# A change to a kernel

A Trainium2 kernel in Tile. Each change is traced through the code before it is run; then its result is given, and at the end why.

## The inputs

From the reference program:

~~~python
D_MODEL = 1024
BATCH = 1
SEQ = 512
DEPTH = 2
GRID_W = 64
CTX_LEN = 256
HEAD_DIM = 64
BRANCH_W = 256
N_BRANCH = 4
A_Q_HEADS = 4
A_KV_HEADS = 2
D_Q_HEADS = 4
D_KV_HEADS = 2
FNET_GROUPS = 4
SGU_GROUPS = 4
GROUP_W = 64
CHUNK = 128
Q_BLOCK = 128
WINDOW = 128
ROPE_BASE = 10000.0
EPS = 1e-6
KV_W = 128
IN_SIZES = (BRANCH_W, KV_W, KV_W, BRANCH_W,
            BRANCH_W, KV_W, KV_W, BRANCH_W,
            BRANCH_W, BRANCH_W,
            BRANCH_W, BRANCH_W, BRANCH_W)
IN_W = 9 * BRANCH_W + 4 * KV_W
kernel_name = "hybrid_prefix_dit_block"
_drawn_inputs = setup_inputs
def setup_inputs(seed: int = 0) -> dict:
    key = jax.random.key(seed)
    ks = jax.random.split(key, 24)
    f32 = jnp.float32
    nrm = lambda k, shape, s: jax.random.normal(k, shape, f32) * s
    return {
        'x': nrm(ks[0], (BATCH, SEQ, D_MODEL), 1.0),
        'c': nrm(ks[1], (BATCH, D_MODEL), 1.0),
        'ctx': nrm(ks[2], (BATCH, CTX_LEN, D_MODEL), 1.0),
        'c_ctx': nrm(ks[3], (D_MODEL,), 1.0),
        'norm_w': 1.0 + nrm(ks[4], (DEPTH, D_MODEL), 0.02),
        'w_ada': nrm(ks[5], (DEPTH, D_MODEL, 3 * D_MODEL), 0.5 * D_MODEL ** -0.5),
        'b_ada': nrm(ks[6], (DEPTH, 3 * D_MODEL), 0.02),
        'w_in': nrm(ks[7], (DEPTH, D_MODEL, IN_W), D_MODEL ** -0.5),
        'qn_a': 1.0 + nrm(ks[8], (DEPTH, HEAD_DIM), 0.02),
        'kn_a': 1.0 + nrm(ks[9], (DEPTH, HEAD_DIM), 0.02),
        'qn_d': 1.0 + nrm(ks[10], (DEPTH, HEAD_DIM), 0.02),
        'kn_d': 1.0 + nrm(ks[11], (DEPTH, HEAD_DIM), 0.02),
        'sink_d': nrm(ks[12], (DEPTH, D_Q_HEADS), 0.5),
        'w_fnet': nrm(ks[13], (DEPTH, FNET_GROUPS, GROUP_W, GROUP_W), GROUP_W ** -0.5),
        'w_sp': nrm(ks[14], (DEPTH, SGU_GROUPS, CHUNK, CHUNK), CHUNK ** -0.5),
        'b_sp': 1.0 + nrm(ks[15], (DEPTH, SGU_GROUPS, CHUNK), 0.02),
        'w_br': nrm(ks[16], (DEPTH, N_BRANCH, BRANCH_W, D_MODEL), BRANCH_W ** -0.5),
        'w_merge': nrm(ks[17], (DEPTH, D_MODEL, N_BRANCH * D_MODEL), D_MODEL ** -0.5),
        'b_merge': nrm(ks[18], (DEPTH, N_BRANCH * D_MODEL), 0.02),
        'w_out': nrm(ks[19], (DEPTH, D_MODEL, D_MODEL), D_MODEL ** -0.5),
    }
def setup_inputs(seed=0):
    import zlib
    import numpy as np
    out = dict(_drawn_inputs(seed))
    spreads = {}
    factors = {'ctx': 5.779,
     'norm_w': 8.0,
     'b_ada': 3.632,
     'qn_a': 8.0,
     'kn_a': 8.0,
     'qn_d': 8.0,
     'kn_d': 8.0,
     'sink_d': 8.0,
     'b_sp': 8.0,
     'b_merge': 8.0}
    for name, (base, spread) in spreads.items():
        noise = np.random.default_rng([zlib.crc32(name.encode()), seed]).standard_normal(out[name].shape)
        drawn = base * np.exp(spread * noise) if base else spread * noise
        out[name] = jnp.asarray(drawn.astype(out[name].dtype))
    for name, factor in factors.items():
        out[name] = (out[name] * factor).astype(out[name].dtype)
    return out
~~~

## The kernel

This version passes the check below. Parts that the changes do not touch are left out, as marked.

~~~python
import numpy as np
import concourse.bass as bass
from concourse import mybir
dt = mybir.dt
F32 = dt.float32
F32R = dt.float32r
BF16 = dt.bfloat16
AF = mybir.ActivationFunctionType
ALU = mybir.AluOpType
AX = mybir.AxisListType
P = 128
D = 1024
KT = 8
NL = 512
NC = 256
NT = NL + NC
DEPTH = 2
EPS = 1e-6
NEG = -1.0e30
(B_K1, B_K2, B_QA1, B_QA2, B_V0, B_V1, B_QD1, B_QD2, B_AZ, B_DZ, B_CV0, B_CV1,
 B_CU, B_CZ, B_BF, B_BZ) = (0, 1, 2, 3, 4, 5, 6, 7, 8, 10, 12, 13, 14, 16, 18, 20)
NBLK = 22
R_A, R_D, R_B, R_C = 0, 1, 2, 3
S_BADA, S_NORM, S_BM, S_QK, S_SINK, S_N = 0, 24, 32, 64, 70, 74
C_COS, C_SIN, C_ID, C_BONE, C_CC, C_SC, C_N = (0, 512, 1024, 1152, 1280, 1408, 1536)
def hybrid_trunk(tc, xt, cv, win, wm, wo, wada, sm, bsp, wsp, wfn, kc, kmask, dfl, dfc, out):
    nc = tc.nc
    V = nc.vector
    A = nc.scalar
    G = nc.gpsimd
    T = nc.tensor
    from contextlib import ExitStack
    with ExitStack() as es:
        def pool(name, bufs, space=bass.MemoryType.SB):
            return es.enter_context(tc.tile_pool(name=name, bufs=bufs, space=space))
        pc = pool("const", 1)
        ph = pool("h", 16)
        pk = pool("k", 10)
        pq = pool("q", 4)
        pm = pool("m", 8)
        pz = pool("z", 4)
        py = pool("yb", 8)
        ps = pool("sc", 5)
        pw = pool("w", 3)
        pg = pool("small", 8)
        pp = pool("psum", 4, bass.MemoryType.PSUM)
        pps = pool("psum_s", 1, bass.MemoryType.PSUM)
        ppt = pool("psum_t", 2, bass.MemoryType.PSUM)
        pd = pool("dram", 1, bass.MemoryType.DRAM)
        def mm_tile(n, name):
            t = pp.tile([P, 512], F32, name=name, tag="mm")
            return t[:, :n]
        def sc(name, n=NT, dtype=F32):
            t = ps.tile([P, NT], dtype, name=name, tag="sc")
            return t[:, :n] if n != NT else t
        def mt(name, dtype=F32):
            return pm.tile([P, NT], dtype, name=name, tag="m")
        def small(name, n=1):
            t = pg.tile([P, 8], F32, name=name, tag="small")
            return t[:, :n]
        k = pc.tile([P, C_N], F32, name="kconst")
        nc.scalar.dma_start(k, kc)
        cos, sin = k[:, C_COS:C_COS + NL], k[:, C_SIN:C_SIN + NL]
        ident = k[:, C_ID:C_ID + P]
        bone = k[:, C_BONE:C_BONE + P]
        kb = pc.tile([P, 3 * P], BF16, name="kbf")
# ... lines 67 to 71 left out
        ones = pc.tile([P, P], F32, name="ones")
# ... lines 73 to 75 left out
        craw = pc.tile([P, KT, 2], F32, name="craw")
        nc.scalar.dma_start(craw, cv)
        cth = pc.tile([P, KT, 2], F32, name="cth")
        A.activation(cth, craw, AF.Tanh, scale=0.5)
        V.tensor_scalar(cth, cth, 0.5, 0.5, op0=ALU.mult, op1=ALU.add)
        cpad = pc.tile([P, KT, 32], F32, name="cpad")
        V.memset(cpad, 0.0)
        V.tensor_mul(cpad[:, :, 0:2], cth, craw)
        x2d = pd.tile([P, KT, NT], F32, name="x2d")
        cnt = [0]
        def wsplit(src, n, name):
            raw = pw.tile([P, 640], F32, name=f"wr_{name}", tag="wraw", bufs=2)
            nc.sync.dma_start(raw[:, :n], src)
            hi = pw.tile([P, 640], F32R, name=f"wh_{name}", tag="whi")
            lo = pw.tile([P, 640], F32R, name=f"wl_{name}", tag="wlo", bufs=2)
            A.copy(hi[:, :n], raw[:, :n])
            cnt[0] += 1
            eng = V if cnt[0] % 2 else G
            eng.tensor_sub(lo[:, :n], raw[:, :n], hi[:, :n].bitcast(F32))
            return hi, lo
        def mm3(ps_l, ps_c, wh, wl, xh, xl, first, last):
            for dst, c0, c1 in ((ps_l, 0, NL), (ps_c, NL, NT)):
                if dst is None:
                    continue
                T.matmul(dst, wh, xh[:, c0:c1], start=first, stop=False)
                T.matmul(dst, wh, xl[:, c0:c1], start=False, stop=False)
            for dst, c0, c1 in ((ps_l, 0, NL), (ps_c, NL, NT)):
                if dst is None:
                    continue
                T.matmul(dst, wl, xh[:, c0:c1], start=False, stop=last)
        def split(full, w, n0=0, hname="", pl=None, eng=None):
            hi, lo = pl(hname + "h"), pl(hname + "l")
            A.copy(hi[:, n0:w], full[:, n0:w])
            (eng or G).tensor_sub(lo[:, n0:w], full[:, n0:w], hi[:, n0:w].bitcast(F32))
            return hi, lo
        def rsqrt(dst, src_ps, n, scale, tmp):
            for pst, c0, c1 in src_ps:
                V.tensor_scalar(tmp[:, c0:c1], pst, scale, EPS, op0=ALU.mult, op1=ALU.add)
            c0, c1 = src_ps[0][1], src_ps[-1][2]
            A.activation(dst[:, c0:c1], tmp[:, c0:c1], AF.Abs_reciprocal_sqrt)
            return c0, c1
        def newton(y, v, t, c0, c1):
            A.activation(t[:, c0:c1], y[:, c0:c1], AF.Square)
            V.scalar_tensor_tensor(out=t[:, c0:c1], in0=t[:, c0:c1], scalar=-0.5,
                                   in1=v[:, c0:c1], op0=ALU.mult, op1=ALU.mult)
            V.scalar_tensor_tensor(out=y[:, c0:c1], in0=t[:, c0:c1], scalar=1.5,
                                   in1=y[:, c0:c1], op0=ALU.add, op1=ALU.mult)
        xin = None
        for l in range(DEPTH):
            last = l == DEPTH - 1
            W = NT if not last else NL
            smt = pc.tile([P, S_N], F32, name=f"sm{l}")
            nc.scalar.dma_start(smt, sm[l])
            bmh = pc.tile([P, 32], F32, name=f"bmh{l}")
            V.tensor_scalar(bmh, smt[:, S_BM:S_BM + 32], 0.5, None, op0=ALU.mult)
            nsink = pc.tile([P, 4], F32, name=f"ns{l}")
            V.tensor_scalar(nsink, smt[:, S_SINK:S_SINK + 4], -1.0, None, op0=ALU.mult)
            mod = pc.tile([P, 24, 2], F32, name=f"mod{l}")
            def ada(jb):
                acc = mm_tile(512, f"ada{l}_{jb}")
                for kk in range(KT):
                    w = pw.tile([P, 640], F32, name=f"aw{l}_{jb}_{kk}", tag="wraw", bufs=2)
                    nc.sync.dma_start(w[:, :512], wada[l, jb, kk])
                    g = 32 * (kk % 4)
                    T.matmul(acc[g:g + 32, :], cpad[:, kk, :], w[:, :512],
                             start=(kk < 4), stop=(kk >= 4), tile_position=(0, g))
                asb = sc(f"asb{l}_{jb}", 512)
                V.tensor_copy(asb, acc)
                tp = ppt.tile([P, 512], F32, name=f"atp{l}_{jb}", tag="t")
                for i in range(4):
                    T.transpose(tp[:, i * P:(i + 1) * P], asb[:, i * P:(i + 1) * P], ident)
                red = small(f"ared{l}_{jb}", 8)
                V.tensor_reduce(out=red.rearrange("p (i v) -> p i v", v=2),
                                in_=tp.rearrange("p (i g c) -> p i c g", g=4, c=32)[:, :, 0:2, :],
                                op=ALU.add, axis=AX.X)
                V.tensor_tensor(out=mod[:, 4 * jb:4 * jb + 4, :],
                                in0=red.rearrange("p (i v) -> p i v", v=2),
                                in1=smt[:, S_BADA + 4 * jb:S_BADA + 4 * jb + 4].unsqueeze(2).to_broadcast([P, 4, 2]),
                                op=ALU.add)
            amul = pc.tile([P, KT, 2], F32, name=f"amul{l}")
            def mk_a(h):
                s = slice(4 * h, 4 * h + 4)
                V.scalar_tensor_tensor(
                    out=amul[:, s, :], in0=mod[:, 8 + 4 * h:12 + 4 * h, :], scalar=1.0,
                    in1=smt[:, S_NORM + 4 * h:S_NORM + 4 * h + 4].unsqueeze(2).to_broadcast([P, 4, 2]),
                    op0=ALU.add, op1=ALU.mult)
            if l == 0:
# ... lines 163 to 168 left out
            for kk in range(KT):
                if kk == 0:
                    acc = pk.tile([P, NT], F32, name=f"sq{l}_{kk}", tag="k")
# ... lines 172 to 179 left out
            rv = pk.tile([P, NT], F32, name=f"rv{l}", tag="k")
            rr = pk.tile([P, NT], F32, name=f"rr{l}", tag="k")
            rt = pk.tile([P, NT], F32, name=f"rt{l}", tag="k")
            c0, c1 = rsqrt(rr, [(nl_ps, 0, NL), (nc_ps, NL, NT)], NT, 1.0 / D, rv)
            newton(rr, rv, rt, c0, c1)
            hh, hl = [], []
            for half in range(2):
                if l == 0:
                    ada(half)
                    ada(2 + half)
                else:
                    ada(half)
                    ada(2 + half)
                mk_a(half)
                for kk in range(4 * half, 4 * half + 4):
                    t = sc(f"hx{l}_{kk}")
                    V.tensor_mul(t, xin[kk], rr)
                    hi = ph.tile([P, NT], F32R, name=f"hh{l}_{kk}", tag="h")
                    lo = ph.tile([P, NT], F32R, name=f"hl{l}_{kk}", tag="h")
# ... lines 199 to 204 left out
                    hl.append(lo)
            def proj(b, name, ctx=True, lat=True):
                pl_ = mm_tile(NL, f"pl_{name}{l}") if lat else None
                pcx = mm_tile(NC, f"pc_{name}{l}") if ctx else None
                for half in range(2):
                    wh, wl = wsplit(win[l, b, :, half * 512:half * 512 + 512], 512, f"{name}{l}_{half}")
                    for i in range(4):
                        kk = half * 4 + i
                        mm3(pl_, pcx, wh[:, i * P:(i + 1) * P], wl[:, i * P:(i + 1) * P],
                            hh[kk], hl[kk], kk == 0, kk == KT - 1)
                r = []
                if lat:
                    r.append((pl_, 0, NL))
                if ctx:
                    r.append((pcx, NL, NT))
                return r
            def vproj(b0, name, ntok):
                accs = [pp.tile([P, 2, 256], F32, name=f"v_{name}{l}_{i}", tag="mm")
# ... lines 223 to 239 left out
            def rope(p1, p2, col, name, rope_lat=True):
                c0, c1 = p1[0][1], p1[-1][2]
                cs = slice(c0, c1)
                s1, s2 = mt(f"s1{name}"), mt(f"s2{name}")
                t1, t2 = mt(f"t1{name}"), mt(f"t2{name}")
                for (pa, q0, q1), (pb, _, _) in zip(p1, p2):
                    A.activation(t1[:, q0:q1], pa, AF.Copy, scale=smt[:, col:col + 1])
                    A.activation(s1[:, q0:q1], pa, AF.Square)
                    A.activation(t2[:, q0:q1], pb, AF.Copy, scale=smt[:, col + 1:col + 2])
                    A.activation(s2[:, q0:q1], pb, AF.Square)
                G.tensor_add(s1[:, cs], s1[:, cs], s2[:, cs])
                ss = []
                for (_, q0, q1) in p1:
                    st = mm_tile(q1 - q0, f"ss{name}{q0}")
                    T.matmul(st, bone, s1[:, q0:q1], start=True, stop=True)
                    ss.append((st, q0, q1))
                r = mt(f"r{name}")
                rsqrt(r, ss, None, 1.0 / 64, s2)
                newton(r, s2, s1, c0, c1)
                V.tensor_mul(t1[:, cs], t1[:, cs], r[:, cs])
                G.tensor_mul(t2[:, cs], t2[:, cs], r[:, cs])
                L = slice(0, NL)
                V.tensor_mul(s1[:, L], t1[:, L], sin)
                G.tensor_mul(s2[:, L], t2[:, L], sin)
                V.tensor_mul(t1[:, L], t1[:, L], cos)
                V.tensor_mul(r[:, L], t2[:, L], cos)
                V.tensor_sub(t1[:, L], t1[:, L], s2[:, L])
                V.tensor_add(t2[:, L], s1[:, L], r[:, L])
                o = []
                for i, t in enumerate((t1, t2)):
                    hi, lo = mt(f"yh{i}{name}", F32R), sc(f"yl{i}{name}", dtype=F32R)
                    A.copy(hi[:, cs], t[:, cs])
                    V.tensor_sub(lo[:, cs], t[:, cs], hi[:, cs].bitcast(F32))
                    o.append((hi, lo))
                return o, cs
            def stack_q(yy, cs, name):
                tiles = []
                for kv in range(2):
                    qt_ = pq.tile([P, 2, NT], F32R, name=f"qs{name}{kv}", tag="q")
                    for hh_ in range(2):
                        h = 2 * kv + hh_
                        for half in range(2):
                            for part in range(2):
                                nc.sync.dma_start(
                                    qt_[64 * part + 32 * half:64 * part + 32 * half + 32, hh_, cs].bitcast(F32),
                                    yy[half][part][32 * h:32 * h + 32, cs].bitcast(F32))
                    tiles.append(qt_)
                return tiles
            def stack_k(yy, cs, br, name):
                res = []
                for kv in range(2):
                    pair = []
                    for part in range(2):
                        kt_ = pk.tile([P, NT], F32R, name=f"ks{name}{kv}{part}", tag="k")
# ... lines 294 to 306 left out
            KS = [stack_k(yk, csk, 0, "a" + nm), stack_k(yk, csk, 1, "d" + nm)]
# ... lines 308 to 310 left out
            QA = stack_q(yq, csq, "a" + nm)
            va = vproj(B_V0, "v", 6)
            vt = []
            for i in range(2):
                vt.append(pk.tile([P, 3, 256], F32, name=f"vt{l}_{i}", tag="k"))
            for t in range(6):
                A.copy(vt[t // 3][:, t % 3, :], va[t // 2][:, t % 2, :])
            def vtile(t, br, kv):
                return vt[t // 3][:, t % 3, br * P + kv * 64: br * P + kv * 64 + 64]
            def zproj(b, name):
                res = []
                for kk in range(2):
                    z = proj(b + kk, f"{name}{kk}", ctx=not last)
                    th = sc(f"th{name}{kk}{l}")
                    zt = pz.tile([P, NT], F32, name=f"z{name}{kk}{l}", tag="z")
                    for pst, q0, q1 in z:
                        A.activation(th[:, q0:q1], pst, AF.Tanh, scale=0.5)
                        V.scalar_tensor_tensor(out=zt[:, q0:q1], in0=th[:, q0:q1], scalar=1.0,
                                               in1=pst, op0=ALU.add, op1=ALU.mult)
                    res.append(zt)
                return res
            def ytile(nm_):
                return py.tile([P, NT], F32R, name=nm_, tag="yb")
            def finish(o_parts, zt, name):
                f = sc(f"yf{name}")
                for ap, q0, q1 in o_parts:
                    V.scalar_tensor_tensor(out=f[:, q0:q1], in0=ap, scalar=0.5, in1=zt[:, q0:q1],
                                           op0=ALU.mult, op1=ALU.mult)
                return split(f, W, 0, f"yb{name}", ytile)
            def attend(br, kv, QS, zt):
                kp = KS[br][kv]
                o_l = mm_tile(NL, f"ol{br}{kv}{l}")
                o_c = mm_tile(NC, f"oc{br}{kv}{l}") if not last else None
                for qt_ in range(W // P):
                    lat = qt_ < 4
                    pts = []
                    for hh_ in range(2):
                        h = 2 * kv + hh_
                        tagn = f"{br}{h}{qt_}{l}"
                        s = pps.tile([P, 1024], F32, name=f"s{tagn}", tag="s")
                        qap = QS[kv][:, hh_, qt_ * P:(qt_ + 1) * P]
                        if not lat:
                            k0, kts = 512, [4, 5]
                            T.matmul(s[:, 512:768], qap, kp[0][:, NL:NT], start=True, stop=False)
# ... lines 355 to 379 left out
                        mx = small(f"mx{tagn}")
                        V.reduce_max(out=mx, in_=sv, axis=AX.X)
                        ng = small(f"ng{tagn}")
                        if br == 0:
                            V.tensor_scalar(ng, mx, -0.125, None, op0=ALU.mult)
                        else:
                            V.tensor_scalar(ng, mx, -0.125, nsink[:, h:h + 1], op0=ALU.mult, op1=ALU.min)
                        p = sc(f"p{tagn}")
                        sm_ = small(f"su{tagn}")
                        A.activation(p[:, :nk], sv, AF.Exp, bias=ng, scale=0.125, accum_out=sm_)
                        if br == 1:
                            e = small(f"es{tagn}")
                            A.activation(e, smt[:, S_SINK + h:S_SINK + h + 1], AF.Exp, bias=ng)
                            V.tensor_add(sm_, sm_, e)
                        rs = small(f"rs{tagn}")
                        V.reciprocal(rs, sm_)
                        V.tensor_scalar(p[:, :nk], p[:, :nk], rs, None, op0=ALU.mult)
                        pt = sc(f"pt{tagn}")
                        for g0 in range(0, len(kts), 3):
                            g1 = min(len(kts), g0 + 3)
                            tp = ppt.tile([P, 512], F32, name=f"tp{tagn}{g0}", tag="t")
                            for i in range(g0, g1):
                                T.transpose(tp[:, (i - g0) * P:(i - g0 + 1) * P],
                                            p[:, i * P:(i + 1) * P], ident)
                            if g0 == 0:
                                V.tensor_copy(pt[:, g0 * P:g1 * P], tp[:, :(g1 - g0) * P])
                            else:
                                A.copy(pt[:, g0 * P:g1 * P], tp[:, :(g1 - g0) * P])
                        pts.append(pt)
                    dst = o_l[:, qt_ * P:(qt_ + 1) * P] if lat else o_c[:, (qt_ - 4) * P:(qt_ - 3) * P]
                    for i, kt_ in enumerate(kts):
                        for hh_ in range(2):
                            T.matmul(dst[64 * hh_:64 * hh_ + 64, :], vtile(kt_, br, kv),
                                     pts[hh_][:, i * P:(i + 1) * P], start=(i == 0),
                                     stop=(i == len(kts) - 1), tile_position=(0, 64 * hh_))
                parts = [(o_l, 0, NL)]
                if not last:
                    parts.append((o_c, NL, NT))
                return finish(parts, zt, f"{br}{kv}{l}")
            def run_attn(br, QS, z):
                return [attend(br, kv, QS, z[kv]) for kv in range(2)]
            M = [None] * KT
            MH, ML = [None] * KT, [None] * KT
            def merge(r, yb, first, final):
                for j in range(KT):
                    g_l = mm_tile(NL, f"gl{l}{r}{j}")
                    g_c = mm_tile(NC, f"gc{l}{r}{j}") if not last else None
                    y_l = mm_tile(NL, f"yl{l}{r}{j}")
                    y_c = mm_tile(NC, f"yc{l}{r}{j}") if not last else None
                    for half in range(2):
                        wh, wl = wsplit(wm[l, r, j, :, half * 640:half * 640 + 640], 640,
                                        f"m{l}{r}{j}{half}")
                        for i in range(5):
                            kk = half * 5 + i
                            a, b = wh[:, i * P:(i + 1) * P], wl[:, i * P:(i + 1) * P]
                            if kk < KT:
                                mm3(g_l, g_c, a, b, hh[kk], hl[kk], kk == 0, kk == KT - 1)
                            else:
                                mm3(y_l, y_c, a, b, yb[kk - KT][0], yb[kk - KT][1], kk == KT, kk == KT + 1)
                    g = sc(f"g{l}{r}{j}")
                    if first:
                        M[j] = mt(f"M{l}{j}")
                        dst = M[j]
                    else:
                        dst = g
                    segs = [(g_l, y_l, 0, NL)] + ([(g_c, y_c, NL, NT)] if not last else [])
                    for gp, yp, q0, q1 in segs:
                        A.activation(g[:, q0:q1], gp, AF.Tanh, scale=0.5,
                                     bias=bmh[:, r * 8 + j:r * 8 + j + 1])
                        V.scalar_tensor_tensor(out=dst[:, q0:q1], in0=g[:, q0:q1], scalar=1.0, in1=yp,
                                               op0=ALU.add, op1=ALU.mult)
                    if not first:
                        (V if final else G).tensor_add(M[j][:, :W], M[j][:, :W], g[:, :W])
                    if final:
                        hi = pk.tile([P, NT], F32R, name=f"MH{l}{j}", tag="k")
                        if j % 2 == 0:
                            mlp = pq.tile([P, 2, NT], F32R, name=f"ML{l}{j}", tag="q")
                        lo = mlp[:, j % 2, :]
                        A.activation(hi[:, :W], M[j][:, :W], AF.Copy, scale=0.5)
                        V.scalar_tensor_tensor(out=lo[:, :W], in0=M[j][:, :W], scalar=0.5,
                                               in1=hi[:, :W].bitcast(F32), op0=ALU.mult, op1=ALU.subtract)
                        MH[j], ML[j] = hi, lo
            az = zproj(B_AZ, "a")
            pq1 = proj(B_QD1, "qd1", ctx=not last)
            pq2 = proj(B_QD2, "qd2", ctx=not last)
            yq, csq = rope(pq1, pq2, S_QK + 2, "qd" + nm)
            QD = stack_q(yq, csq, "d" + nm)
            yb_a = run_attn(0, QA, az)
            dz = zproj(B_DZ, "d")
            yb_d = run_attn(1, QD, dz)
            merge(R_A, yb_a, True, False)
            merge(R_D, yb_d, False, False)
            wspt = sc(f"wsp{l}", 512)
            nc.scalar.dma_start(wspt, wsp[l])
            bspt = sc(f"bsp{l}", 256)
            nc.scalar.dma_start(bspt, bsp[l])
            u = pq.tile([P, 2, NT], F32, name=f"u{l}", tag="q")
            for kk in range(2):
                for pst, q0, q1 in proj(B_CU + kk, f"cu{kk}", ctx=not last):
                    A.activation(u[:, kk, q0:q1], pst, AF.Gelu)
            ntok = W // P
            vps = vproj(B_CV0, "cv", ntok)
            vg = pq.tile([P, 6, 256], F32, name=f"vg{l}", tag="q")
            for t in range(ntok):
                A.activation(vg[:, t, :], vps[t // 2][:, t % 2, :], AF.Gelu)
            cz = zproj(B_CZ, "c")
            yb_c = []
            for kk in range(2):
                sp_l = mm_tile(NL, f"spl{l}{kk}")
                sp_c = mm_tile(NC, f"spc{l}{kk}") if not last else None
                for t in range(ntok):
                    dst = sp_l[:, t * P:(t + 1) * P] if t < 4 else sp_c[:, (t - 4) * P:(t - 3) * P]
# ... lines 492 to 498 left out
                for pst, q0, q1 in segs:
                    nch = (q1 - q0) // P
                    V.tensor_tensor(out=o[:, q0:q1].rearrange("p (m q) -> p m q", q=P),
                                    in0=pst.rearrange("p (m q) -> p m q", q=P),
                                    in1=bspt[:, kk * P:(kk + 1) * P].unsqueeze(1).to_broadcast([P, nch, P]),
                                    op=ALU.add)
                G.tensor_mul(o[:, :W], o[:, :W], u[:, kk, :W])
                yb_c.append(finish([(o[:, :W], 0, W)], cz[kk], f"2{kk}{l}"))
            merge(R_C, yb_c, False, False)
            gcs = []
            for kk in range(2):
                wf = sc(f"wf{l}{kk}", P)
                nc.scalar.dma_start(wf, wfn[l, kk])
                gp = mm_tile(2 * P, f"gcs{l}{kk}")
                T.matmul(gp[:, :P], cc2, wf, start=True, stop=True)
                T.matmul(gp[:, P:], sc2, wf, start=True, stop=True)
                gt = pc.tile([P, 2 * P], F32, name=f"gt{l}{kk}", tag=f"gt{kk}")
                V.tensor_copy(gt, gp)
                gcs.append(gt)
            bf = pq.tile([P, 2, NT], F32, name=f"bf{l}", tag="q")
            for kk in range(2):
                for pst, q0, q1 in proj(B_BF + kk, f"bf{kk}", ctx=not last):
                    A.copy(bf[:, kk, q0:q1], pst)
            bz = zproj(B_BZ, "b")
            ys = []
            for t in range(ntok):
                yp = pp.tile([P, 2, 256], F32, name=f"yp{l}{t}", tag="mm")
                for kk in range(2):
                    T.matmul(yp[:, kk, :], bf[:, kk, t * P:(t + 1) * P], gcs[kk], start=True, stop=True)
                y = pk.tile([P, 2, 256], F32, name=f"ys{l}{t}", tag="k")
                V.tensor_copy(y, yp)
                ys.append(y)
            o_parts = [[], []]
            for tab, t0, nm_, n, q0 in ((dfl, 0, 4, NL, 0), (dfc, 4, 2, NC, NL)):
                if last and t0:
                    continue
                accs = [mm_tile(n, f"df{l}{q0}{kk}") for kk in range(2)]
                for m in range(nm_):
                    for f in range(2):
                        tb = sc(f"tab{l}{q0}{m}{f}", n)
                        nc.scalar.dma_start(tb, tab[m, f])
                        for kk in range(2):
                            T.matmul(accs[kk], ys[t0 + m][:, kk, f * P:(f + 1) * P], tb,
                                     start=(m == 0 and f == 0), stop=(m == nm_ - 1 and f == 1))
                for kk in range(2):
                    o_parts[kk].append((accs[kk], q0, q0 + n))
            yb_b = [finish(o_parts[kk], bz[kk], f"3{kk}{l}") for kk in range(2)]
            ada(4)
            ada(5)
            merge(R_B, yb_b, False, True)
            xnew = []
            for i in range(KT):
                pl_ = mm_tile(NL, f"ow{l}{i}")
                pcx = mm_tile(NC, f"ox{l}{i}") if not last else None
                for half in range(2):
                    wh, wl = wsplit(wo[l, i, :, half * 512:half * 512 + 512], 512, f"o{l}{i}{half}")
# ... lines 555 to 560 left out
                xn = ph.tile([P, NT], F32, name=f"xn{l}{i}", tag="h") if not last else xr
# ... lines 562 to 571 left out
def _shape_constants():
# ... lines 573 to 580 left out
    kc[:, C_COS:C_COS + NL] = np.tile(np.cos(ang), (4, 1))
    kc[:, C_SIN:C_SIN + NL] = np.tile(np.sin(ang), (4, 1))
# ... lines 583 to 588 left out
    th = 2 * np.pi * ((c[:, None] * c[None, :]) % 64) / 64
    kc[:, C_CC:C_CC + P] = np.kron(np.eye(2), np.cos(th))
    kc[:, C_SC:C_SC + P] = np.kron(np.eye(2), np.sin(th))
    def dft(n):
        m = np.arange(n)
        th = 2 * np.pi * ((m[:, None] * m[None, :]) % n) / n
        s = 1.0 / np.sqrt(n * 64.0)
        tab = np.stack([np.cos(th) * s, -np.sin(th) * s], 0)
        return np.ascontiguousarray(tab.reshape(2, n // P, P, n).transpose(1, 0, 2, 3)).astype(f)
    return kc, kmask, dft(NL), dft(NC)
def _layouts(x, c, ctx, c_ctx, norm_w, w_ada, b_ada, w_in, qn_a, kn_a, qn_d, kn_d, sink_d,
             w_fnet, w_sp, b_sp, w_br, w_merge, b_merge, w_out):
    f = np.float32
    L = DEPTH
# ... lines 603 to 606 left out
    d2 = d1 + 16
    def heads(off, n, dims):
        return np.concatenate([off + 64 * h + dims for h in range(n)])
    aq, ak, av, az, dq, dk, dv, dz, bf, bz, cu, cvv, cz = np.cumsum(
# ... lines 611 to 625 left out
    for b, ci in ((B_V0, np.concatenate([av + r, dv + r])), (B_CV0, cvv + np.arange(256))):
        w = w_in[:, :, ci].reshape(L, 2, 4, P, 256).transpose(0, 1, 3, 2, 4)
        win[:, b:b + 2] = w.reshape(L, 2, P, 1024)
    g = w_merge.reshape(L, KT, P, 4, KT, P).transpose(0, 3, 4, 2, 1, 5)
    y = w_br.reshape(L, 4, 2, P, KT, P).transpose(0, 1, 4, 3, 2, 5)
    wm = np.concatenate([g, y], 4).reshape(L, 4, KT, P, 1280)
    wo = w_out.reshape(L, KT, P, KT, P).transpose(0, 3, 2, 1, 4).reshape(L, KT, P, 1024)
    wada = w_ada.reshape(L, KT, P, 6, 512).transpose(0, 3, 1, 2, 4)
    sm = np.zeros((L, P, S_N), f)
    sm[:, :, S_BADA:S_BADA + 24] = b_ada.reshape(L, 24, P).transpose(0, 2, 1)
    sm[:, :, S_NORM:S_NORM + 8] = norm_w.reshape(L, 8, P).transpose(0, 2, 1)
    sm[:, :, S_BM:S_BM + 32] = b_merge.reshape(L, 32, P).transpose(0, 2, 1)
    for i, (w, dd) in enumerate(((qn_a, d1), (qn_a, d2), (qn_d, d1), (qn_d, d2))):
        sm[:, :, S_QK + i] = np.tile(w[:, dd], (1, 4))
    for i, dd in enumerate((d1, d2)):
        sm[:, :, S_QK + 4 + i] = np.concatenate([np.tile(kn_a[:, dd], (1, 2)),
                                                 np.tile(kn_d[:, dd], (1, 2))], 1)
    sm[:, :, S_SINK:S_SINK + 4] = sink_d[:, None, :]
    bsp = np.repeat(b_sp, 64, axis=1).reshape(L, 2, P, P).transpose(0, 2, 1, 3).reshape(L, P, 256)
    wsp = w_sp.transpose(0, 3, 1, 2).reshape(L, P, 512)
    wfn = np.zeros((L, 2, P, P), f)
    for kk in range(2):
# ... lines 648 to 652 left out
_ORDER = ["xt", "cv", "win", "wm", "wo", "wada", "sm", "bsp", "wsp", "wfn", "kc", "kmask", "dfl", "dfc"]
def kernel(**inputs):
# ... lines 655 to 660 left out
    for name in _ORDER:
        a = np.ascontiguousarray(arrs[name])
        arrays[f"in_{name}_dram"] = a
        args.append(nc.dram_tensor(f"in_{name}_dram", a.shape, mybir.dt.from_np(a.dtype),
                                   kind="ExternalInput").ap())
    args.append(nc.dram_tensor("out_0_dram", (P, KT, NL), F32, kind="ExternalOutput").ap())
# ... lines 667 to 672 left out
~~~

## The check

Each version is built for the chip and then run in the instruction-level simulator with its race detector on. The run must end, and the outputs must be finite and agree with the reference within bounds. A version can fail by a data race, a semaphore race, a deadlock, NaN or inf, wrong values, a read of memory that it has not written, or a refusal by the build. The simulator fills memory that was never written with NaN and refuses most reads of bytes that still belong to an earlier tile. Tile gives a tile its slot at its first write; tiles of one tag take their slots in the order in which the code first writes them, while other ready work may be reordered; a deadlock over slots is found when the kernel is built.

## Change 1, to the kernel above

~~~diff
--- before.py
+++ after.py
@@ -40,11 +40,13 @@
         pm = pool("m", 8)
         pz = pool("z", 4)
         py = pool("yb", 8)
-        ps = pool("sc", 5)
+        ps = pool("sc", 3)
+        ppb = pool("p", 3)
         pw = pool("w", 3)
         pg = pool("small", 8)
-        pp = pool("psum", 4, bass.MemoryType.PSUM)
+        pp = pool("psum", 3, bass.MemoryType.PSUM)
         pps = pool("psum_s", 1, bass.MemoryType.PSUM)
+        ppo = pool("psum_o", 1, bass.MemoryType.PSUM)
         ppt = pool("psum_t", 2, bass.MemoryType.PSUM)
         pd = pool("dram", 1, bass.MemoryType.DRAM)
         def mm_tile(n, name):
@@ -93,16 +95,16 @@
             eng = V if cnt[0] % 2 else G
             eng.tensor_sub(lo[:, :n], raw[:, :n], hi[:, :n].bitcast(F32))
             return hi, lo
-        def mm3(ps_l, ps_c, wh, wl, xh, xl, first, last):
+        def mm3(ps_l, ps_c, wh, wl, xh, xl, first, last, cfirst=True, clast=True):
             for dst, c0, c1 in ((ps_l, 0, NL), (ps_c, NL, NT)):
                 if dst is None:
                     continue
-                T.matmul(dst, wh, xh[:, c0:c1], start=first, stop=False)
+                T.matmul(dst, wh, xh[:, c0:c1], start=first and (c0 == 0 or cfirst), stop=False)
                 T.matmul(dst, wh, xl[:, c0:c1], start=False, stop=False)
             for dst, c0, c1 in ((ps_l, 0, NL), (ps_c, NL, NT)):
                 if dst is None:
                     continue
-                T.matmul(dst, wl, xh[:, c0:c1], start=False, stop=last)
+                T.matmul(dst, wl, xh[:, c0:c1], start=False, stop=last and (c0 == 0 or clast))
         def split(full, w, n0=0, hname="", pl=None, eng=None):
             hi, lo = pl(hname + "h"), pl(hname + "l")
             A.copy(hi[:, n0:w], full[:, n0:w])
@@ -120,38 +122,48 @@
                                    in1=v[:, c0:c1], op0=ALU.mult, op1=ALU.mult)
             V.scalar_tensor_tensor(out=y[:, c0:c1], in0=t[:, c0:c1], scalar=1.5,
                                    in1=y[:, c0:c1], op0=ALU.add, op1=ALU.mult)
+        def ada(la, jb, wide=False):
+            acc = mm_tile(512, f"ada{la}_{jb}")
+            chunks = ((0, 3), (3, 6), (6, 8)) if wide else [(i, i + 1) for i in range(KT)]
+            for k0, k1 in chunks:
+                if wide:
+                    w = pq.tile([P, 3, 512], F32, name=f"aw{la}_{jb}_{k0}", tag="q")
+                    nc.sync.dma_start(w[:, :k1 - k0], wada[la, jb, :, k0:k1])
+                else:
+                    w = pw.tile([P, 1, 512], F32, name=f"aw{la}_{jb}_{k0}", tag="wraw", bufs=2)
+                    nc.sync.dma_start(w, wada[la, jb, :, k0:k1])
+                for kk in range(k0, k1):
+                    g = 32 * (kk % 4)
+                    T.matmul(acc[g:g + 32, :], cpad[:, kk, :], w[:, kk - k0],
+                             start=(kk < 4), stop=(kk >= 4), tile_position=(0, g))
+            asb = sc(f"asb{la}_{jb}", 512)
+            V.tensor_copy(asb, acc)
+            tp = ppt.tile([P, 512], F32, name=f"atp{la}_{jb}", tag="t")
+            for i in range(4):
+                T.transpose(tp[:, i * P:(i + 1) * P], asb[:, i * P:(i + 1) * P], ident)
+            red = small(f"ared{la}_{jb}", 8)
+            V.tensor_reduce(out=red.rearrange("p (i v) -> p i v", v=2),
+                            in_=tp.rearrange("p (i g c) -> p i c g", g=4, c=32)[:, :, 0:2, :],
+                            op=ALU.add, axis=AX.X)
+            bada = smts[la][:, S_BADA + 4 * jb:S_BADA + 4 * jb + 4]
+            V.tensor_tensor(out=mods[la][:, 4 * jb:4 * jb + 4, :],
+                            in0=red.rearrange("p (i v) -> p i v", v=2),
+                            in1=bada.unsqueeze(2).to_broadcast([P, 4, 2]), op=ALU.add)
+        smts, mods = [], []
+        for l in range(DEPTH):
+            smt = pc.tile([P, S_N], F32, name=f"sm{l}")
+            nc.scalar.dma_start(smt, sm[l])
+            smts.append(smt)
+            mods.append(pc.tile([P, 24, 2], F32, name=f"mod{l}"))
         xin = None
         for l in range(DEPTH):
             last = l == DEPTH - 1
             W = NT if not last else NL
-            smt = pc.tile([P, S_N], F32, name=f"sm{l}")
-            nc.scalar.dma_start(smt, sm[l])
+            smt, mod = smts[l], mods[l]
             bmh = pc.tile([P, 32], F32, name=f"bmh{l}")
             V.tensor_scalar(bmh, smt[:, S_BM:S_BM + 32], 0.5, None, op0=ALU.mult)
             nsink = pc.tile([P, 4], F32, name=f"ns{l}")
             V.tensor_scalar(nsink, smt[:, S_SINK:S_SINK + 4], -1.0, None, op0=ALU.mult)
-            mod = pc.tile([P, 24, 2], F32, name=f"mod{l}")
-            def ada(jb):
-                acc = mm_tile(512, f"ada{l}_{jb}")
-                for kk in range(KT):
-                    w = pw.tile([P, 640], F32, name=f"aw{l}_{jb}_{kk}", tag="wraw", bufs=2)
-                    nc.sync.dma_start(w[:, :512], wada[l, jb, kk])
-                    g = 32 * (kk % 4)
-                    T.matmul(acc[g:g + 32, :], cpad[:, kk, :], w[:, :512],
-                             start=(kk < 4), stop=(kk >= 4), tile_position=(0, g))
-                asb = sc(f"asb{l}_{jb}", 512)
-                V.tensor_copy(asb, acc)
-                tp = ppt.tile([P, 512], F32, name=f"atp{l}_{jb}", tag="t")
-                for i in range(4):
-                    T.transpose(tp[:, i * P:(i + 1) * P], asb[:, i * P:(i + 1) * P], ident)
-                red = small(f"ared{l}_{jb}", 8)
-                V.tensor_reduce(out=red.rearrange("p (i v) -> p i v", v=2),
-                                in_=tp.rearrange("p (i g c) -> p i c g", g=4, c=32)[:, :, 0:2, :],
-                                op=ALU.add, axis=AX.X)
-                V.tensor_tensor(out=mod[:, 4 * jb:4 * jb + 4, :],
-                                in0=red.rearrange("p (i v) -> p i v", v=2),
-                                in1=smt[:, S_BADA + 4 * jb:S_BADA + 4 * jb + 4].unsqueeze(2).to_broadcast([P, 4, 2]),
-                                op=ALU.add)
             amul = pc.tile([P, KT, 2], F32, name=f"amul{l}")
             def mk_a(h):
                 s = slice(4 * h, 4 * h + 4)
@@ -185,11 +197,8 @@
             hh, hl = [], []
             for half in range(2):
                 if l == 0:
-                    ada(half)
-                    ada(2 + half)
-                else:
-                    ada(half)
-                    ada(2 + half)
+                    ada(0, half, True)
+                    ada(0, 2 + half, True)
                 mk_a(half)
                 for kk in range(4 * half, 4 * half + 4):
                     t = sc(f"hx{l}_{kk}")
@@ -321,11 +330,10 @@
                 res = []
                 for kk in range(2):
                     z = proj(b + kk, f"{name}{kk}", ctx=not last)
-                    th = sc(f"th{name}{kk}{l}")
                     zt = pz.tile([P, NT], F32, name=f"z{name}{kk}{l}", tag="z")
                     for pst, q0, q1 in z:
-                        A.activation(th[:, q0:q1], pst, AF.Tanh, scale=0.5)
-                        V.scalar_tensor_tensor(out=zt[:, q0:q1], in0=th[:, q0:q1], scalar=1.0,
+                        A.activation(zt[:, q0:q1], pst, AF.Tanh, scale=0.5)
+                        V.scalar_tensor_tensor(out=zt[:, q0:q1], in0=zt[:, q0:q1], scalar=1.0,
                                                in1=pst, op0=ALU.add, op1=ALU.mult)
                     res.append(zt)
                 return res
@@ -339,10 +347,12 @@
                 return split(f, W, 0, f"yb{name}", ytile)
             def attend(br, kv, QS, zt):
                 kp = KS[br][kv]
-                o_l = mm_tile(NL, f"ol{br}{kv}{l}")
-                o_c = mm_tile(NC, f"oc{br}{kv}{l}") if not last else None
+                f = sc(f"yf{br}{kv}{l}")
+                o = None
                 for qt_ in range(W // P):
                     lat = qt_ < 4
+                    if qt_ in (0, 4):
+                        o = ppo.tile([P, 512], F32, name=f"o{br}{kv}{qt_}{l}", tag="o")
                     pts = []
                     for hh_ in range(2):
                         h = 2 * kv + hh_
@@ -384,7 +394,7 @@
                             V.tensor_scalar(ng, mx, -0.125, None, op0=ALU.mult)
                         else:
                             V.tensor_scalar(ng, mx, -0.125, nsink[:, h:h + 1], op0=ALU.mult, op1=ALU.min)
-                        p = sc(f"p{tagn}")
+                        p = ppb.tile([P, NT], F32, name=f"p{tagn}", tag="p")
                         sm_ = small(f"su{tagn}")
                         A.activation(p[:, :nk], sv, AF.Exp, bias=ng, scale=0.125, accum_out=sm_)
                         if br == 1:
@@ -394,7 +404,7 @@
                         rs = small(f"rs{tagn}")
                         V.reciprocal(rs, sm_)
                         V.tensor_scalar(p[:, :nk], p[:, :nk], rs, None, op0=ALU.mult)
-                        pt = sc(f"pt{tagn}")
+                        pt = ppb.tile([P, NT], F32, name=f"pt{tagn}", tag="p")
                         for g0 in range(0, len(kts), 3):
                             g1 = min(len(kts), g0 + 3)
                             tp = ppt.tile([P, 512], F32, name=f"tp{tagn}{g0}", tag="t")
@@ -406,16 +416,17 @@
                             else:
                                 A.copy(pt[:, g0 * P:g1 * P], tp[:, :(g1 - g0) * P])
                         pts.append(pt)
-                    dst = o_l[:, qt_ * P:(qt_ + 1) * P] if lat else o_c[:, (qt_ - 4) * P:(qt_ - 3) * P]
+                    dst = o[:, (qt_ % 4) * P:(qt_ % 4 + 1) * P]
                     for i, kt_ in enumerate(kts):
                         for hh_ in range(2):
                             T.matmul(dst[64 * hh_:64 * hh_ + 64, :], vtile(kt_, br, kv),
                                      pts[hh_][:, i * P:(i + 1) * P], start=(i == 0),
                                      stop=(i == len(kts) - 1), tile_position=(0, 64 * hh_))
-                parts = [(o_l, 0, NL)]
-                if not last:
-                    parts.append((o_c, NL, NT))
-                return finish(parts, zt, f"{br}{kv}{l}")
+                    if qt_ in (3, 5):
+                        q0, q1 = (0, NL) if lat else (NL, NT)
+                        V.scalar_tensor_tensor(out=f[:, q0:q1], in0=o[:, :q1 - q0], scalar=0.5,
+                                               in1=zt[:, q0:q1], op0=ALU.mult, op1=ALU.mult)
+                return split(f, W, 0, f"yb{br}{kv}{l}", ytile)
             def run_attn(br, QS, z):
                 return [attend(br, kv, QS, z[kv]) for kv in range(2)]
             M = [None] * KT
@@ -423,9 +434,9 @@
             def merge(r, yb, first, final):
                 for j in range(KT):
                     g_l = mm_tile(NL, f"gl{l}{r}{j}")
-                    g_c = mm_tile(NC, f"gc{l}{r}{j}") if not last else None
                     y_l = mm_tile(NL, f"yl{l}{r}{j}")
-                    y_c = mm_tile(NC, f"yc{l}{r}{j}") if not last else None
+                    gyc = mm_tile(NL, f"gc{l}{r}{j}") if not last else None
+                    g_c, y_c = (gyc[:, :NC], gyc[:, NC:]) if not last else (None, None)
                     for half in range(2):
                         wh, wl = wsplit(wm[l, r, j, :, half * 640:half * 640 + 640], 640,
                                         f"m{l}{r}{j}{half}")
@@ -433,16 +444,16 @@
                             kk = half * 5 + i
                             a, b = wh[:, i * P:(i + 1) * P], wl[:, i * P:(i + 1) * P]
                             if kk < KT:
-                                mm3(g_l, g_c, a, b, hh[kk], hl[kk], kk == 0, kk == KT - 1)
+                                mm3(g_l, g_c, a, b, hh[kk], hl[kk], kk == 0, kk == KT - 1, True, False)
                             else:
-                                mm3(y_l, y_c, a, b, yb[kk - KT][0], yb[kk - KT][1], kk == KT, kk == KT + 1)
+                                mm3(y_l, y_c, a, b, yb[kk - KT][0], yb[kk - KT][1], kk == KT, kk == KT + 1, False)
                     g = sc(f"g{l}{r}{j}")
                     if first:
                         M[j] = mt(f"M{l}{j}")
                         dst = M[j]
                     else:
                         dst = g
-                    segs = [(g_l, y_l, 0, NL)] + ([(g_c, y_c, NL, NT)] if not last else [])
+                    segs = ([(g_c, y_c, NL, NT)] if not last else []) + [(g_l, y_l, 0, NL)]
                     for gp, yp, q0, q1 in segs:
                         A.activation(g[:, q0:q1], gp, AF.Tanh, scale=0.5,
                                      bias=bmh[:, r * 8 + j:r * 8 + j + 1])
@@ -459,20 +470,6 @@
                         V.scalar_tensor_tensor(out=lo[:, :W], in0=M[j][:, :W], scalar=0.5,
                                                in1=hi[:, :W].bitcast(F32), op0=ALU.mult, op1=ALU.subtract)
                         MH[j], ML[j] = hi, lo
-            az = zproj(B_AZ, "a")
-            pq1 = proj(B_QD1, "qd1", ctx=not last)
-            pq2 = proj(B_QD2, "qd2", ctx=not last)
-            yq, csq = rope(pq1, pq2, S_QK + 2, "qd" + nm)
-            QD = stack_q(yq, csq, "d" + nm)
-            yb_a = run_attn(0, QA, az)
-            dz = zproj(B_DZ, "d")
-            yb_d = run_attn(1, QD, dz)
-            merge(R_A, yb_a, True, False)
-            merge(R_D, yb_d, False, False)
-            wspt = sc(f"wsp{l}", 512)
-            nc.scalar.dma_start(wspt, wsp[l])
-            bspt = sc(f"bsp{l}", 256)
-            nc.scalar.dma_start(bspt, bsp[l])
             u = pq.tile([P, 2, NT], F32, name=f"u{l}", tag="q")
             for kk in range(2):
                 for pst, q0, q1 in proj(B_CU + kk, f"cu{kk}", ctx=not last):
@@ -482,6 +479,11 @@
             vg = pq.tile([P, 6, 256], F32, name=f"vg{l}", tag="q")
             for t in range(ntok):
                 A.activation(vg[:, t, :], vps[t // 2][:, t % 2, :], AF.Gelu)
+            prio_a = tc.tile_snap_priority()
+            wb = py.tile([P, NT], F32, name=f"wsp{l}", tag="yb")
+            wspt, bspt = wb[:, :512], wb[:, 512:]
+            nc.scalar.dma_start(wspt, wsp[l])
+            nc.scalar.dma_start(bspt, bsp[l])
             cz = zproj(B_CZ, "c")
             yb_c = []
             for kk in range(2):
@@ -504,15 +506,28 @@
                                     op=ALU.add)
                 G.tensor_mul(o[:, :W], o[:, :W], u[:, kk, :W])
                 yb_c.append(finish([(o[:, :W], 0, W)], cz[kk], f"2{kk}{l}"))
-            merge(R_C, yb_c, False, False)
+            pq1 = proj(B_QD1, "qd1", ctx=not last)
+            pq2 = proj(B_QD2, "qd2", ctx=not last)
+            yq, csq = rope(pq1, pq2, S_QK + 2, "qd" + nm)
+            QD = stack_q(yq, csq, "d" + nm)
+            az = zproj(B_AZ, "a")
+            with tc.high_priority(offset=tc.tile_snap_priority() - prio_a):
+                yb_a = run_attn(0, QA, az)
+            prio_d = tc.tile_snap_priority()
+            dz = zproj(B_DZ, "d")
+            with tc.high_priority(offset=tc.tile_snap_priority() - prio_a):
+                yb_d = run_attn(1, QD, dz)
+            merge(R_C, yb_c, True, False)
+            merge(R_A, yb_a, False, False)
             gcs = []
+            gtile = pq.tile([P, 2, 2 * P], F32, name=f"gt{l}", tag="q")
             for kk in range(2):
                 wf = sc(f"wf{l}{kk}", P)
                 nc.scalar.dma_start(wf, wfn[l, kk])
                 gp = mm_tile(2 * P, f"gcs{l}{kk}")
                 T.matmul(gp[:, :P], cc2, wf, start=True, stop=True)
                 T.matmul(gp[:, P:], sc2, wf, start=True, stop=True)
-                gt = pc.tile([P, 2 * P], F32, name=f"gt{l}{kk}", tag=f"gt{kk}")
+                gt = gtile[:, kk, :]
                 V.tensor_copy(gt, gp)
                 gcs.append(gt)
             bf = pq.tile([P, 2, NT], F32, name=f"bf{l}", tag="q")
@@ -528,23 +543,28 @@
                 y = pk.tile([P, 2, 256], F32, name=f"ys{l}{t}", tag="k")
                 V.tensor_copy(y, yp)
                 ys.append(y)
-            o_parts = [[], []]
+            fb = [sc(f"yf3{kk}{l}") for kk in range(2)]
             for tab, t0, nm_, n, q0 in ((dfl, 0, 4, NL, 0), (dfc, 4, 2, NC, NL)):
                 if last and t0:
                     continue
                 accs = [mm_tile(n, f"df{l}{q0}{kk}") for kk in range(2)]
                 for m in range(nm_):
                     for f in range(2):
-                        tb = sc(f"tab{l}{q0}{m}{f}", n)
+                        tb = ppb.tile([P, NT], F32, name=f"tab{l}{q0}{m}{f}", tag="p")[:, :n]
                         nc.scalar.dma_start(tb, tab[m, f])
                         for kk in range(2):
                             T.matmul(accs[kk], ys[t0 + m][:, kk, f * P:(f + 1) * P], tb,
                                      start=(m == 0 and f == 0), stop=(m == nm_ - 1 and f == 1))
                 for kk in range(2):
-                    o_parts[kk].append((accs[kk], q0, q0 + n))
-            yb_b = [finish(o_parts[kk], bz[kk], f"3{kk}{l}") for kk in range(2)]
-            ada(4)
-            ada(5)
+                    V.scalar_tensor_tensor(out=fb[kk][:, q0:q0 + n], in0=accs[kk], scalar=0.5,
+                                           in1=bz[kk][:, q0:q0 + n], op0=ALU.mult, op1=ALU.mult)
+            yb_b = [split(fb[kk], W, 0, f"yb3{kk}{l}", ytile) for kk in range(2)]
+            ada(l, 4)
+            ada(l, 5)
+            merge(R_D, yb_d, False, False)
+            if not last:
+                for jb in range(4):
+                    ada(1, jb)
             merge(R_B, yb_b, False, True)
             xnew = []
             for i in range(KT):
@@ -630,7 +650,7 @@
     y = w_br.reshape(L, 4, 2, P, KT, P).transpose(0, 1, 4, 3, 2, 5)
     wm = np.concatenate([g, y], 4).reshape(L, 4, KT, P, 1280)
     wo = w_out.reshape(L, KT, P, KT, P).transpose(0, 3, 2, 1, 4).reshape(L, KT, P, 1024)
-    wada = w_ada.reshape(L, KT, P, 6, 512).transpose(0, 3, 1, 2, 4)
+    wada = w_ada.reshape(L, KT, P, 6, 512).transpose(0, 3, 2, 1, 4)
     sm = np.zeros((L, P, S_N), f)
     sm[:, :, S_BADA:S_BADA + 24] = b_ada.reshape(L, 24, P).transpose(0, 2, 1)
     sm[:, :, S_NORM:S_NORM + 8] = norm_w.reshape(L, 8, P).transpose(0, 2, 1)
~~~

### Trace

1. The hunks in order.
   - Pools: `sc` 5 to 3, new `p` 3, `psum` 4 to 3, new `psum_o` 1.
   - `mm3`: gains `cfirst`, `clast`.
   - `ada`: hoisted; takes `la`, `wide`; the wide form loads into tag `q`. `smts`, `mods` are made up front.
   - Layer 0 runs `ada(0, ..)` at its start; layer 1 no longer runs it there.
   - `zproj`: tanh goes in place into `zt`.
   - `attend`: `o` from `psum_o`, `f` from `sc`, `p`/`pt` from the new pool.
   - `merge`: `g_c`, `y_c` share the bank `gyc`; segments reversed.
   - Branch order becomes C, QD, A, D, with raised priority on attention; `wsp`/`bsp` move to tag `yb`.
   - `gt` moves to tag `q`, `tab` to `p`; the DFT result goes straight into `fb`.
   - `merge(R_D)` and layer 1's `ada(1, 0..3)` come before `merge(R_B)`.
   - `wada` is transposed on the host.

2. PSUM banks: `mm` 3, `s` of 1024 fp32 = 2, `o` 1, `t` 2, which is 8 of 8.

3. SBUF per partition, in bytes, for the visible tiles: h 49152, k 30720, q 24576, m 24576, z 12288, yb 24576, sc 9216, p 9216, w 2·2560+3·2560+2·2560 = 17920, small 256. That is 202496. Constants: 6144+768+512+64+64+1024+640+256+64+384+128 = 10048, now without `gt`. Total 212544. The Trainium skill's SBUF page gives about 208 KiB usable, so a few hundred bytes remain. Net growth over the passing code is +3072 for one more large tile and −2048 for `gt`. Lines 67 to 75 could hide another small constant; the visible sum fits.

4. `wada` layout. `reshape(L, KT, P, 6, 512).transpose(0, 3, 2, 1, 4)` gives [L, 6, P, KT, 512]. `wada[la, jb, :, k0:k1]` is [P, k, 512]. Wide chunks 0–3, 3–6, 6–8 fill `w[:, :3]`, `w[:, :3]`, `w[:, :2]`; kk=7 reads `w[:, 1]`, which is written. The narrow form [P, 1, 512] fits the 640-wide `wraw` slot. A wide tile is 6144 bytes, exactly a `q` slot.

5. Is `mod` complete before use? Layer 0: jb 0 and 2 fill columns 0–3 and 8–11, and `mk_a(0)` reads 8–11; jb 1 and 3 serve half 1. Layer 1: `ada(1, jb)` for jb 0..3 fills 0–15 during layer 0. Columns 16–23 come from `ada(l, 4)`, `ada(l, 5)`. `smts[la]` is loaded for both layers before the loop. All written first.

6. Shared bank `gyc`. kk=0: g_c starts with True and clears the whole bank's bits on all four quadrants. At kk=8 `cfirst=False`, so y_c's first matmul has start False on columns 256–511, whose bits are clear: it overwrites. Then kk=9 accumulates and sets stop. The Trainium skill's PSUM page names this idiom for disjoint columns, with the first flag only on the first matmul in the bank. Could y_c run before g_c's start? Both are TensorE writes to one bank of one tile, kept in queue order. g_c's bits survive because no second start is issued there. Values correct.

7. `mm` with 3 slots.
   - `merge` takes g_l, gyc, y_l: exactly 3. The next g_l waits at most for the tanh of the former.
   - `rope` in layer 0 takes four: pl1, pc1, pl2, pc2. Does pc2 block? pl1 is freed by the copies into t1 and s1, which need only pl1; pc2 then takes its slot.
   - `va` uses 3 tiles (t//2 up to 2); the accumulator count in `vproj` is partly left out.
   - DFT accumulators: 2, read into `fb`, then 2 more. No cycle.

8. `attend`. `o` at qt 0 serves qt 0–3; the read at qt 3 covers 512 columns. At qt 4 a new `o` waits for that read, which depends on nothing later; columns 0–255 are filled by qt 4 and 5 and read at 5. In layer 1 only qt 0–3 run. Tag `p`: p0, pt0, p1 fill three slots; pt1 takes p0's after its transposes; pt0 and pt1 are freed by the output matmuls. Progress holds.

9. Tag `yb`, 8 slots, order wb, c×4, a×4, d×4, b×4. The ninth tile, the last of a, takes wb's slot, free after the spatial unit. The suspicious place: yb_d is written in code before `merge(R_C)`, yet c and a fill all 8. Does it lock? The first yb_d write waits for all of `merge(R_C)`. That merge needs sc slots: f(1,0) and f(1,1) come earlier in the tag and stay held, since their splits wait for yb slots. That is 2 of 3, leaving one for `g`, and each `g` is freed within its j. `M` takes 8 m slots, free after QD's stack. `mm`, `whi`, `wlo`, `wraw` are used earlier only by work that does not need yb_d, and attention no longer uses `mm`. So merge C can run ahead, frees c's four slots, and yb_d follows. yb_b needs a's slots, freed by `merge(R_A)`, earlier in code.

10. Tag `q`, 4 slots: QA×2, u, vg fill it. QD×2 need u and vg, both consumed by branch C before. gtile and bf take QA's slots after `run_attn(0)`. ML's four follow QD, gtile and bf, all done. Layer 0's twelve wide tiles precede QA and are freed by their matmuls.

11. Other tags. `z`: cz, az fill 4; dz takes cz's, bz takes az's, both finished earlier. `k`: KS 8 and vt 2 are consumed by attention before ys. `sc`: branch C needs o and f, the rope two lo tiles, and fb two with asb the third; the splits of fb free on their own.

12. New operands. `zproj` reads zt from SBUF and pst from PSUM on VectorE: one PSUM input, in place element by element. `merge` reads y_c after ScalarE's tanh through `g`, so the shared bank's two readers are ordered. GpSimd is given no PSUM operand. `wb` holds 512+256 = 768 columns, both halves loaded by DMA before use. `merge(R_C, .., True, ..)` is the first to write M; the others add, with bias and weights still indexed by `r`.

13. The priority offset only changes the choice among ready work; first writes per tag keep code order, so step 9 stands. Forecast: pass. The riskiest access is the write of yb_d before `merge(R_C)`, closed by the third `sc` slot left for `g = sc(f"g{l}{r}{j}")`. The remaining risk is the thin SBUF margin and the left-out lines.

Verdict before the run: it passes the check (chance of passing: 83 in 100).

### Result

The version passed the check.

## Why change 1 passed

A near version deadlocked:

~~~text
DeadlockException: Deadlock detected!
Tile aw0_4_2_4959 (needed by I-4960, InstDMACopy from kernel.py::134) is waiting for a slot of tag 'wraw' of pool 'w' (bufs=2); all of that tag's slots are held by aw0_4_0_4953, aw0_4_1_4956.
Tile df05121_4921 (needed by I-4925, InstMatmult from kernel.py::556) is waiting for a slot of tag 'mm' of pool 'psum' (bufs=3); all of that tag's slots are held by df000_4886, df001_4887, df05120_4920.
Tile tab051211_4934 (needed by I-4935, InstDMACopy from kernel.py::554) is waiting for a slot of tag 'sc' of pool 'sc' (bufs=3); all of that tag's slots are held by tab051200_4922, tab051201_4926, tab051210_4930.
[cut]
~~~

From that version to this one:

~~~diff
--- before.py
+++ after.py
@@ -544,5 +544,5 @@
                 V.tensor_copy(y, yp)
                 ys.append(y)
-            o_parts = [[], []]
+            fb = [sc(f"yf3{kk}{l}") for kk in range(2)]
             for tab, t0, nm_, n, q0 in ((dfl, 0, 4, NL, 0), (dfc, 4, 2, NC, NL)):
                 if last and t0:
@@ -551,5 +551,5 @@
                 for m in range(nm_):
                     for f in range(2):
-                        tb = sc(f"tab{l}{q0}{m}{f}", n)
+                        tb = ppb.tile([P, NT], F32, name=f"tab{l}{q0}{m}{f}", tag="p")[:, :n]
                         nc.scalar.dma_start(tb, tab[m, f])
                         for kk in range(2):
@@ -557,6 +557,7 @@
                                      start=(m == 0 and f == 0), stop=(m == nm_ - 1 and f == 1))
                 for kk in range(2):
-                    o_parts[kk].append((accs[kk], q0, q0 + n))
-            yb_b = [finish(o_parts[kk], bz[kk], f"3{kk}{l}") for kk in range(2)]
+                    V.scalar_tensor_tensor(out=fb[kk][:, q0:q0 + n], in0=accs[kk], scalar=0.5,
+                                           in1=bz[kk][:, q0:q0 + n], op0=ALU.mult, op1=ALU.mult)
+            yb_b = [split(fb[kk], W, 0, f"yb3{kk}{l}", ytile) for kk in range(2)]
             ada(l, 4)
             ada(l, 5)
~~~

The tightest place is the DFT loop of layer 0, because the change cuts `pp` from 4 slots to 3. The loop makes two trips, each taking two `mm` tiles through `accs = [mm_tile(n, f"df{l}{q0}{kk}") for kk in range(2)]`.

In the near version the first pair stayed in `o_parts` until `finish`, which stood after both trips. With the tables in tag `sc` ahead of the `f` of `finish`, that asks for four live tiles. Its message shows this: `df000`, `df001` and `df05120` hold all three slots, and `df05121` waits. The first pair's reader first writes `f` in tag `sc`, behind the tables, whose slots wait for matmuls into `df05121`, so nothing frees a slot.

Of the other two lines, the `sc` line is part of this cycle and the `wraw` line is likely a consequence. Three `tab` tiles are held because each still owes a matmul to `df05121`; `ada`'s `aw0_4_*` tiles need an accumulator from the same tag.

In this version `V.scalar_tensor_tensor(out=fb[kk][:, q0:q0 + n], in0=accs[kk], ...)` ends each trip, so the first pair is drained by a read that needs nothing from the second pair, and its slots come free for it. `fb` then occupies two of three `sc` slots, and the tables use tag `p` instead. The starting kernel also held both pairs, but with 4 slots: 2 + 2 fitted.

The deciding rule, that all live tiles of a tag must fit its `bufs` while tiles of one tag take their slots in the order in which the code first writes them, comes from the message and from the check's text.

On a chip. No chip run of this version is shown, and a pass in the simulator leaves that open.

The trace in hindsight. The forecast was right. The deciding step is 7: "DFT accumulators: 2, read into `fb`, then 2 more." It is correct, but one sentence long, and it does not say that holding both pairs would need four of three slots. Step 13 calls the write of `yb_d` the riskiest; the printed part of the near version's message names `mm`, `wraw` and `sc`, and not `yb`.

Recounted and agreeing: 8 PSUM banks, 212544 visible bytes with a few hundred left, nine `yb` tiles through a's last, 6144 bytes per wide tile. The tables' move to `p` was listed in step 1 but never counted.

Steps 3, 7 and 8 lean partly on left-out lines. The pass settles the thin SBUF margin of step 3 for the build, and the slot order of steps 9 to 11.

To carry over. When a change removes a PSUM slot from a tag, count the accumulators kept alive across loop trips, and find the read that drains each before the next trip's first write needs its slot.
